# A change to a kernel

A Trainium2 kernel in Tile for eight cores. Each change is traced through the code before it is run; then its result is given, and at the end why.

## The inputs

From the reference program:

~~~python
D_MODEL = 1024
BATCH = 1
SEQ = 512
DEPTH = 1
CHUNK = 64
N_MEM = 256
EPS = 1e-6
A_HEADS = 16
A_KV_HEADS = 2
A_HEAD_DIM = 64
A_GROUP = A_HEADS // A_KV_HEADS
WINDOW = 128
WIN_CHUNKS = WINDOW // CHUNK
KEY_SPAN = WIN_CHUNKS * CHUNK
REL_BUCKETS = 32
REL_MAX_DIST = WINDOW
X_HEADS = 4
X_HEAD_DIM = 128
POOL_WINDOWS = (2, 4, 8, 16)
POOL_GROUPS = len(POOL_WINDOWS)
POOL_GROUP_DIM = 128
POOL_WIDTH = POOL_GROUPS * POOL_GROUP_DIM
N_BRANCH = 3
D_FF = -(-8 * D_MODEL // 768) * 256
A_Q = A_HEADS * A_HEAD_DIM
A_KV = A_KV_HEADS * A_HEAD_DIM
X_Q = X_HEADS * X_HEAD_DIM
IN_COLS = A_Q + 2 * A_KV + X_Q + POOL_WIDTH + N_BRANCH * D_MODEL
kernel_name = "hybrid_swa_sink_pool_memxattn_block"
_drawn_inputs = setup_float32
def setup_float32(seed: int = 0) -> dict:
    key = jax.random.key(0)
    ks = jax.random.split(key, 24)
    f32 = jnp.float32
    def nrm(k, shape, fan_in):
        return jax.random.normal(k, shape, f32) * (fan_in ** -0.5)
    def gain(k, shape):
        return jnp.ones(shape, f32) + 0.02 * jax.random.normal(k, shape, f32)
    L = DEPTH
    return {
        "x": jax.random.normal(ks[0], (BATCH, SEQ, D_MODEL), f32),
        "mem": jax.random.normal(ks[1], (BATCH, N_MEM, D_MODEL), f32),
        "norm_mix_pre": gain(ks[2], (L, D_MODEL)),
        "norm_mix_post": gain(ks[3], (L, D_MODEL)),
        "norm_mem": gain(ks[4], (L, D_MODEL)),
        "w_in": nrm(ks[5], (L, D_MODEL, IN_COLS), D_MODEL),
        "rel_bias": 0.1 * jax.random.normal(ks[6], (REL_BUCKETS, A_HEADS), f32),
        "attn_sinks": 0.5 * jax.random.normal(ks[7], (L, A_HEADS), f32),
        "w_mem_kv": nrm(ks[8], (L, D_MODEL, 2 * X_Q), D_MODEL),
        "w_pool_map": nrm(ks[9], (L, POOL_GROUPS, POOL_GROUP_DIM, POOL_GROUP_DIM), POOL_GROUP_DIM),
        "pool_scale": gain(ks[10], (L, POOL_WIDTH)),
        "w_branch_a": nrm(ks[11], (L, A_Q, D_MODEL), A_Q),
        "w_branch_x": nrm(ks[12], (L, X_Q, D_MODEL), X_Q),
        "w_branch_p": nrm(ks[13], (L, POOL_WIDTH, D_MODEL), POOL_WIDTH),
        "w_out": nrm(ks[14], (L, D_MODEL, D_MODEL), D_MODEL),
        "norm_ffn_pre": gain(ks[15], (L, D_MODEL)),
        "norm_ffn_post": gain(ks[16], (L, D_MODEL)),
        "w_ffn_gate": nrm(ks[17], (L, D_MODEL, D_FF), D_MODEL),
        "w_ffn_up": nrm(ks[18], (L, D_MODEL, D_FF), D_MODEL),
        "w_ffn_down": nrm(ks[19], (L, D_FF, D_MODEL), D_FF),
    }
def setup_float32(seed=0):
    import zlib
    import numpy as np
    out = dict(_drawn_inputs(seed))
    spreads = {}
    factors = {'norm_mix_pre': 3.073,
     'norm_mix_post': 3.653,
     'norm_mem': 8.0,
     'rel_bias': 14.997,
     'attn_sinks': 64.0,
     'pool_scale': 9.841,
     'norm_ffn_pre': 3.447,
     'norm_ffn_post': 51.976}
    for name, (base, spread) in spreads.items():
        noise = np.random.default_rng([zlib.crc32(name.encode()), seed]).standard_normal(out[name].shape)
        drawn = base * np.exp(spread * noise) if base else spread * noise
        out[name] = __import__('jax').numpy.asarray(drawn.astype(out[name].dtype))
    for name, factor in factors.items():
        out[name] = (out[name] * factor).astype(out[name].dtype)
    return out
def setup_inputs():
    return {k: jnp.asarray(v).astype(jnp.bfloat16) for k, v in setup_float32(0).items()}
~~~

## The kernel

This version passes the check below.

~~~python
from contextlib import ExitStack
import ml_dtypes
import numpy as np
import concourse.bass as bass
import concourse.tile as tile
from concourse import mybir
from concourse.libnrt import PhysicalAddress, get_dma_mask_from_physical, logical_to_physical_core_id
BF = mybir.dt.bfloat16
F32 = mybir.dt.float32
ACT = mybir.ActivationFunctionType
ALU = mybir.AluOpType
AX = mybir.AxisListType
GROUPS = [list(range(8))]
CORES = ("core_a", "core_b", "hbm")
QUARTER = ("core_b", "hbm")
def input_shard_spec():
    return {
        "w_mem_kv": (None, None, CORES),
        "w_branch_a": (None, None, QUARTER),
        "w_branch_x": (None, None, QUARTER),
        "w_branch_p": (None, None, QUARTER),
        "w_ffn_gate": (None, None, CORES),
        "w_ffn_up": (None, None, CORES),
        "w_ffn_down": (None, CORES, None),
    }
def _bucket(rel):
    nb, max_exact = 16, 8
    n = np.abs(rel)
    large = max_exact + (
        np.log(np.maximum(n, 1) / max_exact) / np.log(128 / max_exact) * (nb - max_exact)
    ).astype(np.int32)
    large = np.minimum(large, nb - 1)
    return (rel > 0).astype(np.int32) * nb + np.where(n < max_exact, n, large)
def _tables():
    rel = np.arange(-127, 65)
    m = np.zeros((128, 128 + 128 + 192 + 128 + 2), np.float32)
    m[:, 0:128] = np.eye(128)
    for h in range(2):
        for q in range(64):
            m[h * 64 + 63 - q, 128 + h * 64 + q] = 1.0
    m[_bucket(rel), 256 + np.arange(192)] = 8.0
    for k in range(4):
        m[k, 448 + (k % 2) * 64 : 448 + (k % 2) * 64 + 64] = 1.0
        m[k, 576 + k // 2] = 1.0
    i = np.arange(128)
    f = (i[:, None] // 4 == i[None, :] // 4).astype(np.float32)
    pc = np.zeros((8, 128, 262), np.float32)
    for r in range(8):
        w, j = r // 4, r % 4
        pc[r, :, 0 : j + 1] = 1.0
        pc[r, :, 4] = float(w)
        pc[r, :, 5] = 0.0 if w else -8e30
        pc[r, :, 6:] = 1.0 / np.minimum(np.arange(256) + 256 * w + 1, (2, 4, 8, 16)[j])
    return m, f, pc
def _sends(arm, targets):
    taken, res = 0, []
    rank = arm.logical % 8
    for r in targets:
        phys = logical_to_physical_core_id(arm.logical - rank + r, arm.node_id_4, trn_type="TRN2")
        free = get_dma_mask_from_physical(arm.pa.phys, phys) & ~taken
        engines = [e for e in range(16) if free >> e & 1][: 16 // len(targets)]
        assert len(engines) == 16 // len(targets)
        mask = sum(1 << e for e in engines)
        taken |= mask
        pa = PhysicalAddress.from_phys(phys)
        res.append((pa.rid, pa.pnc, mask))
    return res
def kernel(tc: tile.TileContext, ins: dict, outs: list) -> None:
    nc = tc.nc
    out = outs[0]
    m_np, f_np, pc_np = _tables()
    d_m = nc.inline_tensor(m_np.astype(ml_dtypes.bfloat16), "c_mats")
    d_f = nc.inline_tensor(f_np, "c_sums")
    d_pc = nc.inline_tensor(pc_np, "c_core")
    x = ins["x"][0]
    mem = ins["mem"][0]
    w_in = ins["w_in"][0].rearrange("(p k) c -> p k c", p=128)
    w_mkv = ins["w_mem_kv"][0].rearrange("(p k) c -> p k c", p=128)
    two = range(2)
    pid = nc.sync.partition_id()
    half, grp = pid // 4, pid % 4
    ppid = nc.gpsimd.partition_id()
    pgrp, pkv = ppid % 4, (ppid % 4) // 2
    es = ExitStack()
    with es:
        cst = es.enter_context(tc.sbuf_pool(name="cst", bufs=1))
        wts = es.enter_context(tc.sbuf_pool(name="wts", bufs=1))
        act = es.enter_context(tc.sbuf_pool(name="act", bufs=1))
        wrk = es.enter_context(tc.sbuf_pool(name="wrk", bufs=2))
        psm = es.enter_context(tc.psum_pool(name="psm", bufs=6))
        pst = es.enter_context(tc.psum_pool(name="pst", bufs=2))
        def mm_ps(shape=None, name="mm"):
            return psm.tile(shape or [128, 512], F32, name=name, tag="mm")
        def tp_ps(shape, name="tp"):
            return pst.tile(shape, BF, name=name, tag="tp")
        x_sb = act.tile([128, 3, 1024], BF, name="x_sb")
        mats = cst.tile([128, 578], BF, name="mats")
        ident, jrev = mats[:, 0:128], mats[:, 128:256]
        rows = cst.tile([9, 128], BF, name="rows")
        gains = cst.tile([128, 2, 8], BF, name="gains")
        rb = cst.tile([32, 4], BF, name="rb")
        sk = cst.tile([4, 1], BF, name="sk")
        mem_sb = act.tile([128, 2, 1024], BF, name="mem_sb")
        nc.scalar.dma_start(out=mem_sb[:, 0, :], in_=mem[0:128, :])
        nc.scalar.dma_start(out=mats[:], in_=d_m[:, :])
        nc.scalar.dma_start(out=gains[:, 0, :], in_=ins["norm_mix_pre"][0].rearrange("(p k) -> p k", p=128))
        nc.scalar.dma_start(out=gains[:, 1, :], in_=ins["norm_mem"][0].rearrange("(p k) -> p k", p=128))
        warm = cst.tile([128, 512], BF, name="warm")
        nc.vector.memset(warm[:], 0.0)
        first = cst.tile([128, 1], F32, name="first")
        nc.scalar.activation(first[:], warm[:, 0:1], ACT.Exp)
        for i in two:
            nc.sync.dma_start(out=x_sb[:, i, :], in_=x[bass.ds(half * 256 + 128 * i, 128), :])
        nc.sync.dma_start(out=x_sb[0:64, 2, :], in_=x[bass.ds(half * 192, 64), :])
        mhalf = cst.tile([128, 1], F32, name="mhalf")
        nc.gpsimd.memset(mhalf[:], -0.5)
        nc.gpsimd.dma_start(out=rb[:], in_=ins["rel_bias"][:, bass.ds(pgrp * 4, 4)])
        nc.gpsimd.dma_start(out=sk[:], in_=ins["attn_sinks"][:, bass.ds(pgrp * 4, 4)].rearrange("a b -> b a"))
        chain = []
        def paced(dst, src, depth=5):
            d = nc.sync.dma_start(out=dst, in_=src)
            if len(chain) >= depth:
                tc.add_manual_dep(
                    d.ins, chain[-depth].name,
                    mybir.DependencyInfo(mybir.DependencyClass.Sync, mybir.DependencyReason.DATA),
                )
            chain.append(d.ins)
        def load_w(name, src, c0, n):
            t = wts.tile([128, 8, n], BF, name=name)
            for kh in range(0, 8, 4 if n > 128 else 8):
                ks = slice(kh, kh + (4 if n > 128 else 8))
                paced(t[:, ks, :], src[:, ks, bass.ds(c0, n)])
            return t
        paced(mem_sb[:, 1, :], mem[128:256, :])
        wkv = load_w("wkv", w_in, 1024, 256)
        wq = load_w("wq", w_in, grp * 256, 256)
        payA = [act.tile([128, 256], BF, name=f"payA{s}") for s in two]
        evA = [act.tile([128, 4, 256], BF, name=f"evA{s}") for s in two]
        pay0 = act.tile([128, 512], BF, name="pay0")
        ev0 = act.tile([128, 4, 512], BF, name="ev0")
        payK = act.tile([128, 256], BF, name="payK")
        evK = act.tile([128, 2, 256], BF, name="evK")
        ypart = [act.tile([128, 1024], BF, name=f"yp{s}") for s in two]
        yrecv = [act.tile([64, 8, 256], BF, name=f"yr{s}") for s in two]
        h2p = [act.tile([128, 8, 32], BF, name=f"h2p{s}") for s in two]
        h2a = [act.tile([128, 8, 8, 32], BF, name=f"h2a{s}") for s in two]
        fpart = [[act.tile([128, 1024], BF, name=f"fp{s}{m}") for m in two] for s in two]
        frecv = [[act.tile([64, 8, 256], BF, name=f"fr{s}{m}") for m in two] for s in two]
        opay = [act.tile([128, 256], BF, name=f"op{s}") for s in two]
        oall = [act.tile([128, 8, 256], BF, name=f"oall{s}") for s in two]
        cc = es.enter_context(
            tc.collective(
                replica_groups=GROUPS,
                shared_outs=[ev0[:], evK[:]] + [t[:] for l in (evA, yrecv, h2a, *frecv, oall) for t in l],
                sems=16,
            )
        )
        sems = iter(cc.sems)
        def exchange(dst, src, **kw):
            sem = next(sems)
            inc = cc.remote_dma_broadcast_einops(dst, src, remote_sem=sem, **kw)
            cc.wait_inc(sem, inc, acquire=[dst])
        def direct(dst, src, targets, slot):
            sem = next(sems)
            for arm in tc.SwitchCoreId([mybir.EngineType.Pool], n=256):
                r = arm.logical % 8
                cc.remote_dma_fused(
                    [
                        bass.RemoteDMATransfer(
                            dma_engine_mask=mask,
                            srcs=[bass.Src(src)],
                            dsts=[bass.Dst(dst[:, slot(r), :], rid=rid, pnc=pnc, write_sem=sem.sem)],
                        )
                        for rid, pnc, mask in _sends(arm, targets(r))
                    ]
                )
            cc.wait_inc(sem, 16, acquire=[dst])
        def half_gather(dst, src):
            direct(dst, src, lambda r: range(r // 4 * 4, r // 4 * 4 + 4), lambda r: r % 4)
        E = mybir.EngineType
        es.enter_context(tc.manual_schedule(engines={E.PE, E.Activation, E.DVE, E.Pool, E.SP}))
        wps = mm_ps(name="warmps")
        def fill(n):
            for _ in range(n):
                nc.tensor.matmul(wps[:, 0:256], warm[:, 0:128], warm[:, 0:256], start=True, stop=True)
        fill(18)
        qblk = act.tile([128, 2, 4, 2, 64], BF, name="qblk")
        nc.vector.memset(qblk[:], 0.0)
        hT = act.tile([128, 8, 320], BF, name="hT")
        mT = act.tile([128, 8, 256], BF, name="mT")
        class Norm:
            def __init__(self, t, name):
                self.t, self.n, self.name = t, t.shape[0], name
                self.sq = act.tile([128, 2], F32, name=name + "_sq")
                self.ms = act.tile([128, 1], F32, name=name + "_ms")
                self.r = act.tile([128, 1], F32, name=name + "_r")
            def squares_act(self):
                n = self.n
                ja = wrk.tile([128, 1024], BF, name="jw", tag="jw")
                nc.scalar.activation(ja[0:n, :], self.t, ACT.Square, accum_out=self.sq[0:n, 0:1])
                self.both = False
            def squares(self):
                t, n, sq = self.t, self.n, self.sq
                self.both = True
                ja = wrk.tile([128, 512], BF, name="ja", tag="ja")
                jv = wrk.tile([128, 512], BF, name="jv", tag="jv")
                nc.scalar.activation(ja[0:n, :], t[:, 0:512], ACT.Square, accum_out=sq[0:n, 0:1])
                nc.vector.scalar_tensor_tensor(
                    jv[0:n, :], t[:, 512:1024], 1.0, t[:, 512:1024], ALU.mult, ALU.mult, accum_out=sq[0:n, 1:2]
                )
            def rstd(self):
                n, sq = self.n, self.sq
                if self.both:
                    nc.vector.tensor_scalar(self.ms[0:n, :], sq[0:n, 0:1], sq[0:n, 1:2], 1024e-6, ALU.add, ALU.add)
                else:
                    nc.vector.tensor_scalar(self.ms[0:n, :], sq[0:n, 0:1], 1024e-6, None, ALU.add)
                nc.gpsimd.tensor_tensor(self.r[0:n, :], self.ms[0:n, :], mhalf[0:n, :], ALU.pow)
            def scale(self):
                nc.vector.tensor_scalar(self.t, self.t, self.r[0 : self.n, :], None, ALU.mult)
            def transpose(self):
                t, n = self.t, self.n
                tv = t.rearrange("n (p k) -> n k p", k=8)
                self.tp = tp_ps([128, 8, n])
                for k in range(8):
                    nc.tensor.transpose(self.tp[:, k, :], tv[:, k, :], ident[0:n, 0:n])
            def evac(self, dst, gain, kd=4):
                n = self.n
                nc.vector.tensor_tensor(
                    dst[:, 0:kd, :], self.tp[:, 0:kd, :], gain[:, 0:kd].unsqueeze(2).to_broadcast([128, kd, n]),
                    ALU.mult,
                )
                for k in range(kd, 8):
                    nc.scalar.mul(dst[:, k, :], self.tp[:, k, :], gain[:, k : k + 1])
        X = [Norm(t, f"x{i}") for i, t in enumerate((x_sb[:, 0, :], x_sb[:, 1, :], x_sb[0:64, 2, :]))]
        M = [Norm(mem_sb[:, i, :], f"m{i}") for i in two]
        gpre = cst.tile([128, 8], F32, name="gpre")
        gmem = cst.tile([128, 8], F32, name="gmem")
        M[0].squares()
        M[0].rstd()
        X[0].squares()
        X[0].rstd()
        X[1].squares()
        fill(6)
        X[0].scale()
        X[0].transpose()
        X[1].rstd()
        ps = mm_ps([4, 192])
        nc.tensor.matmul(ps[:], rb[:], mats[0:32, 256:448], start=True, stop=True)
        fill(1)
        X[2].squares_act()
        M[0].scale()
        X[1].scale()
        X[1].transpose()
        X[2].rstd()
        nc.vector.tensor_scalar(gpre[:], gains[:, 0, :], 32.0, None, ALU.mult)
        X[0].evac(hT[:, :, 64:192], gpre)
        X[2].scale()
        X[2].transpose()
        bvec = cst.tile([4, 192], BF, name="bvec")
        nc.vector.tensor_copy(bvec[:], ps[:])
        X[1].evac(hT[:, :, 192:320], gpre)
        X[2].evac(hT[:, :, 0:64], gpre, 8)
        M[0].transpose()
        wkk = wts.tile([128, 8, 2, 64], BF, name="wkk")
        nc.gpsimd.tensor_copy(
            wkk[:], wkv[:, :, bass.ds(pkv * 64, 64)].unsqueeze(2).to_broadcast([128, 8, 2, 64])
        )
        wv = wts.tile([128, 8, 64], BF, name="wv")
        nc.gpsimd.tensor_copy(wv[:], wkv[:, :, bass.ds(pkv * 64 + 128, 64)])
        brev = cst.tile([128, 2, 128], BF, name="brev")
        for k in range(4):
            a, h = k // 2, k % 2
            src = bvec[k : k + 1, 0:64]
            eng = nc.gpsimd if k % 2 else nc.sync
            eng.dma_start(
                out=brev[h * 64 : (h + 1) * 64, a, :],
                in_=bass.AP(src.tensor, src.offset, [[192, 1], [1, 64], [1, 128]]),
            )
        wm = load_w("wm", w_mkv, 0, 128)
        pc = cst.tile([128, 262], F32, name="pc")
        paced(pc[:], d_pc[bass.ds(pid, 1), :, :].rearrange("a p f -> p (a f)"))
        poolm, keep, neg, inv = pc[:, 0:4], pc[:, 4:5], pc[:, 5:6], pc[:, 6:262]
        wpool = load_w("wpool", w_in, 1792 + grp * 128, 128)
        wmap = cst.tile([128, 128], BF, name="wmap")
        paced(wmap[:], ins["w_pool_map"][0][bass.ds(grp, 1), :, :].rearrange("a c d -> c (a d)"))
        wqx = load_w("wqx", w_in, 1280 + grp * 128, 128)
        wg = [load_w(f"wg{b}", w_in, 2304 + b * 1024 + grp * 256, 256) for b in range(3)]
        def load_b(name, src, nk):
            t = wts.tile([128, nk, 256], BF, name=name)
            for k in range(0, nk, 4):
                paced(t[:, k : k + 4, :], src.rearrange("(k p) c -> p k c", p=128)[:, k : k + 4, :])
            return t
        wba = load_b("wba", ins["w_branch_a"][0], 8)
        wbx = load_b("wbx", ins["w_branch_x"][0], 4)
        wbp = load_b("wbp", ins["w_branch_p"][0], 4)
        wout = wts.tile([128, 2, 1024], BF, name="wout")
        wov = ins["w_out"][0].rearrange("(k p) c -> p k c", p=128)
        paced(wout[:], wov[:, bass.ds(grp * 2, 2), :])
        quad = cst.tile([128, 128], F32, name="quad")
        paced(quad[:], d_f[:, :])
        gpost = cst.tile([128, 256], BF, name="gpost")
        gfpost = cst.tile([128, 256], BF, name="gfpost")
        def row_gain(t, g):
            paced(t[:], ins[g][0].rearrange("(q c) -> q c", q=4).unsqueeze(0).to_broadcast([32, 4, 256]))
        row_gain(gpost, "norm_mix_post")
        xo = [act.tile([128, 256], BF, name=f"xo{s}") for s in two]
        xv = x.rearrange("(w s r i) (q c) -> s w r (i q) c", w=2, s=2, r=8, q=4)
        for s in two:
            paced(xo[s][:], xv[s][:, bass.ds(pid, 1), :, :].rearrange("w r i c -> w (r i) c"))
        wfg = wts.tile([128, 8, 352], BF, name="wfg")
        wfu = wts.tile([128, 8, 352], BF, name="wfu")
        wfd = wts.tile([128, 3, 1024], BF, name="wfd")
        gv = ins["w_ffn_gate"][0].rearrange("(k p) c -> p k c", p=128)
        uv = ins["w_ffn_up"][0].rearrange("(k p) c -> p k c", p=128)
        for t, v in ((wfg, gv), (wfu, uv)):
            for kh in two:
                paced(t[:, kh * 4 : kh * 4 + 4, :], v[:, kh * 4 : kh * 4 + 4, :], 2)
        for f in range(3):
            n = 128 if f < 2 else 96
            paced(wfd[0:n, f, :], ins["w_ffn_down"][0][f * 128 : f * 128 + n, :], 2)
        row_gain(gfpost, "norm_ffn_post")
        kps = mm_ps([128, 320])
        for k in range(8):
            nc.tensor.matmul(
                kps[:], wkk[:, k, :, :].rearrange("p a b -> p (a b)"), hT[:, k, :], start=k == 0, stop=k == 7
            )
        sr = cst.tile([4, 2], BF, name="sr")
        nc.vector.tensor_tensor(sr[:], mats[0:4, 576:578], sk[:].to_broadcast([4, 2]), ALU.mult)
        sps = mm_ps([128, 2])
        nc.tensor.matmul(sps[:], mats[0:4, 448:576], sr[:], start=True, stop=True)
        M[1].squares()
        nc.vector.tensor_scalar(gmem[:], gains[:, 1, :], 32.0, None, ALU.mult)
        M[0].evac(mT[:, :, 0:128], gmem)
        M[1].rstd()
        bs = [cst.tile([128, 2, 2, 128], BF, name=f"bs{s}") for s in two]
        nc.gpsimd.tensor_copy(bs[0][:, :, 0, 64:128], brev[:, :, 64:128])
        nc.gpsimd.tensor_copy(bs[0][:, :, 1, :], brev[:])
        nc.gpsimd.tensor_scalar(bs[0][:, :, 0, 0:64], brev[:, :, 0:64], keep, neg, ALU.mult, ALU.add)
        nc.gpsimd.tensor_copy(bs[1][:], brev[:].unsqueeze(2).to_broadcast([128, 2, 2, 128]))
        kT = act.tile([128, 320], BF, name="kT")
        nc.vector.tensor_copy(kT[:], kps[:])
        nsink = cst.tile([128, 2, 2], F32, name="nsink")
        nc.vector.tensor_scalar(nsink[:], sps[:].unsqueeze(2).to_broadcast([128, 2, 2]), -1.0, None, ALU.mult)
        M[1].scale()
        for a in two:
            ps = mm_ps([128, 256])
            for k in range(8):
                nc.tensor.matmul(
                    ps[:], wq[:, k, a * 128 : (a + 1) * 128], hT[:, k, 64:320], start=k == 0, stop=k == 7
                )
            for h in two:
                hs = slice(h * 64, (h + 1) * 64)
                dst, src = qblk[hs, a, :, h, :], ps[hs, :].rearrange("p (c q) -> p c q", q=64)
                if h:
                    nc.vector.tensor_copy(dst, src)
                else:
                    nc.scalar.copy(dst, src)
        M[1].transpose()
        nc.gpsimd.dma_start(out=rows[0:8, :], in_=ins["norm_ffn_pre"][0].rearrange("(k p) -> k p", p=128))
        nc.gpsimd.dma_start(
            out=rows[8:9, :], in_=ins["pool_scale"][0][bass.ds(pgrp * 128, 128)].rearrange("(a p) -> a p", a=1)
        )
        p = [act.tile([128, 4, 128], BF, name=f"p{s}") for s in two]
        pT = [act.tile([128, 2, 2, 128], BF, name=f"pT{s}") for s in two]
        vt = act.tile([128, 4, 64], BF, name="vt")
        ns = nsink[:].rearrange("p a o -> p (a o)")
        class Window:
            def __init__(self, s):
                self.s = s
                self.nm, self.esk, self.den, self.rden = [
                    act.tile([128, 4], F32, name=f"{n}{s}") for n in ("nm", "esk", "den", "rden")
                ]
            def scores(self):
                s = self.s
                self.S = S = mm_ps([128, 4, 128], "S")
                nc.tensor.matmul(S[:], jrev, bs[s][:].rearrange("p a o k -> p (a o) k"), start=True, stop=False)
                for a in two:
                    for o in two:
                        c = 2 * s + o
                        nc.tensor.matmul(
                            S[:, 2 * a + o, :],
                            qblk[:, a, c, :, :].rearrange("p h q -> p (h q)"),
                            kT[:, 64 * c : 64 * c + 128],
                            start=False,
                            stop=a == 1 and o == 1,
                        )
            def maxes(self):
                nc.vector.tensor_reduce(self.nm[:], self.S[:], AX.X, ALU.max)
                nc.vector.scalar_tensor_tensor(self.nm[:], self.nm[:], -0.125, ns, ALU.mult, ALU.min)
                nc.vector.tensor_tensor(self.esk[:], self.nm[:], ns, ALU.subtract)
            def exps(self):
                for o in range(4):
                    nc.scalar.activation(
                        p[self.s][:, o, :], self.S[:, o, :], ACT.Exp, bias=self.nm[:, o : o + 1], scale=0.125,
                        accum_out=self.den[:, o : o + 1],
                    )
                nc.scalar.activation(self.esk[:], self.esk[:], ACT.Exp)
            def scale(self):
                nc.vector.tensor_tensor(self.den[:], self.den[:], self.esk[:], ALU.add)
                nc.vector.reciprocal(self.rden[:], self.den[:])
                for o in range(4):
                    po = p[self.s][:, o, :]
                    nc.vector.tensor_scalar(po, po, self.rden[:, o : o + 1], None, ALU.mult)
            def transpose(self):
                tp = tp_ps([128, 4, 128])
                for o in range(4):
                    nc.tensor.transpose(tp[:, o, :], p[self.s][:, o, :], ident)
                dst = pT[self.s][:].rearrange("p a o k -> p (a o) k")
                nc.vector.tensor_copy(dst[:, 0:2, :], tp[:, 0:2, :])
                nc.scalar.copy(dst[:, 2:4, :], tp[:, 2:4, :])
            def values(self):
                s = self.s
                O = mm_ps([128, 2, 2, 64], "O")
                for o in two:
                    for h in two:
                        nc.tensor.matmul(
                            O[h * 64 : (h + 1) * 64, :, o, :],
                            vt[:, 2 * s + o, :],
                            pT[s][:, :, o, h * 64 : (h + 1) * 64],
                            start=True,
                            stop=True,
                            tile_position=(0, 64 * h),
                        )
                nc.scalar.copy(payA[s][:], O[:].rearrange("p a o q -> p (a o q)"))
        W = [Window(s) for s in two]
        tg = act.tile([128, 3, 2, 256], BF, name="tg")
        def gate(b, ct):
            ps = mm_ps([128, 256])
            for k in range(8):
                nc.tensor.matmul(
                    ps[:], wg[b][:, k, ct * 128 : (ct + 1) * 128], hT[:, k, 64:320], start=k == 0, stop=k == 7
                )
            return lambda: nc.scalar.activation(tg[:, b, ct, :], ps[:], ACT.Tanh, scale=0.5)
        def project(w, n0):
            ps = mm_ps([128, 320 - n0])
            for k in range(8):
                nc.tensor.matmul(ps[:], w[:, k, :], hT[:, k, n0:320], start=k == 0, stop=k == 7)
            return ps
        W[0].scores()
        M[1].evac(mT[:, :, 128:256], gmem)
        W[0].maxes()
        W[1].scores()
        W[0].exps()
        W[1].maxes()
        kvps = mm_ps([128, 256])
        for k in range(8):
            nc.tensor.matmul(kvps[:], wm[:, k, :], mT[:, k, :], start=k == 0, stop=k == 7)
        nc.vector.tensor_copy(payK[:], kvps[:])
        direct(evK[:], payK[:], lambda r: ((r + 4) % 8, r), lambda r: r // 4)
        vps = mm_ps([128, 4, 64])
        for c in range(4):
            for k in range(8):
                nc.tensor.matmul(
                    vps[:, c, :], hT[:, k, 64 * c : 64 * c + 128], wv[:, k, :], start=k == 0, stop=k == 7
                )
        W[0].scale()
        nc.scalar.copy(vt[:], vps[:])
        W[1].exps()
        W[0].transpose()
        W[0].values()
        half_gather(evA[0][:], payA[0][:])
        pps = project(wpool, 48)
        xg = act.tile([128, 272], F32, name="xg")
        nc.scalar.mul(xg[:, 0:16], pps[:, 0:16], keep)
        nc.scalar.copy(xg[:, 16:272], pps[:, 16:272])
        W[1].scale()
        W[1].transpose()
        qps = project(wqx, 64)
        qxT = act.tile([128, 256], BF, name="qxT")
        nc.scalar.copy(qxT[:], qps[:])
        W[1].values()
        half_gather(evA[1][:], payA[1][:])
        sx = mm_ps([128, 2, 256], "sx")
        for i in two:
            nc.tensor.matmul(sx[:, i, :], qxT[:, i * 128 : (i + 1) * 128], evK[:, 0, :], start=True, stop=True)
        tpv = tp_ps([128, 2, 128])
        for i in two:
            nc.tensor.transpose(tpv[:, i, :], evK[:, 1, i * 128 : (i + 1) * 128], ident)
        g00 = gate(0, 0)
        xs = 128.0 ** -0.5
        nmx = act.tile([128, 2], F32, name="nmx")
        nc.vector.tensor_reduce(nmx[:], sx[:], AX.X, ALU.max)
        nc.vector.tensor_scalar(nmx[:], nmx[:], -xs, None, ALU.mult)
        px = act.tile([128, 2, 256], BF, name="px")
        sumx = act.tile([128, 2], F32, name="sumx")
        for i in two:
            nc.scalar.activation(
                px[:, i, :], sx[:, i, :], ACT.Exp, bias=nmx[:, i : i + 1], scale=xs, accum_out=sumx[:, i : i + 1]
            )
        g00()
        cur = xg
        for l in range(4):
            sh = 1 << l
            lo = 2 * sh - 1
            nxt = wrk.tile([128, 272], F32, name="pw", tag="pw")
            nc.vector.scalar_tensor_tensor(
                nxt[:, lo:272], cur[:, lo - sh : 272 - sh], poolm[:, l : l + 1], cur[:, lo:272], ALU.mult, ALU.add
            )
            cur = nxt
            if l == 2:
                rx = act.tile([128, 2], F32, name="rx")
                nc.vector.reciprocal(rx[:], sumx[:])
                for i in two:
                    nc.vector.tensor_scalar(px[:, i, :], px[:, i, :], rx[:, i : i + 1], None, ALU.mult)
        pm = wrk.tile([128, 256], F32, name="pm")
        nc.gpsimd.tensor_tensor(pm[:], cur[:, 16:272], inv, ALU.mult)
        pd = act.tile([128, 256], BF, name="pd")
        nc.gpsimd.tensor_tensor(pd[:], pm[:], xg[:, 16:272], ALU.subtract)
        mv = act.tile([128, 2, 128], BF, name="mv")
        nc.vector.tensor_copy(mv[:], tpv[:])
        tp = tp_ps([128, 2, 256])
        for m in two:
            for i in two:
                nc.tensor.transpose(tp[:, m, i * 128 : (i + 1) * 128], px[:, i, m * 128 : (m + 1) * 128], ident)
        pxT = act.tile([128, 2, 256], BF, name="pxT")
        nc.vector.tensor_copy(pxT[:], tp[:])
        g01 = gate(0, 1)
        ps = mm_ps([128, 256])
        for m in two:
            nc.tensor.matmul(ps[:], mv[:, m, :], pxT[:, m, :], start=m == 0, stop=m == 1)
        nc.vector.tensor_copy(pay0[:, 0:256], ps[:])
        tpg = tp_ps([128, 9])
        nc.tensor.transpose(tpg[:], rows[:], ident[0:9, 0:9])
        gffn = cst.tile([128, 9], F32, name="gffn")
        nc.vector.tensor_copy(gffn[:], tpg[:])
        pscale = gffn[:, 8:9]
        wps2 = mm_ps([128, 256])
        nc.tensor.matmul(wps2[:], wmap[:], pd[:], start=True, stop=True)
        nc.scalar.mul(pay0[:, 256:512], wps2[:], pscale)
        half_gather(ev0[:], pay0[:])
        g01()
        for b in (1, 2):
            for ct in two:
                gate(b, ct)()
        def gated(s, b, wb, nk):
            ps = mm_ps([128, 2, 128])
            for ct in two:
                for k in range(nk):
                    if b:
                        rhs = ev0[:, k, (b - 1) * 256 + 128 * s : (b - 1) * 256 + 128 * s + 128]
                    else:
                        rhs = evA[s][:, k // 2, (k % 2) * 128 : (k % 2) * 128 + 128]
                    nc.tensor.matmul(
                        ps[:, ct, :], wb[:, k, ct * 128 : (ct + 1) * 128], rhs, start=k == 0, stop=k == nk - 1
                    )
            gy = act.tile([128, 2, 128], F32, name=f"gy{s}{b}")
            nc.vector.scalar_tensor_tensor(
                gy[:], tg[:, b, :, 128 * s : 128 * s + 128], 1.0, ps[:], ALU.add, ALU.mult
            )
            return gy
        ga = [gated(s, 0, wba, 8) for s in two]
        fill(6)
        for s in two:
            gx = gated(s, 1, wbx, 4)
            nc.vector.tensor_tensor(gx[:], ga[s][:], gx[:], ALU.add)
            gp = gated(s, 2, wbp, 4)
            mg = act.tile([128, 2, 128], BF, name=f"mg{s}")
            nc.vector.tensor_tensor(mg[:], gx[:], gp[:], ALU.add)
            for hf in two:
                ps = mm_ps()
                for ct in two:
                    nc.tensor.matmul(
                        ps[:], mg[:, ct, :], wout[:, ct, hf * 512 : (hf + 1) * 512], start=ct == 0, stop=ct == 1
                    )
                dst = ypart[s][:, hf * 512 : (hf + 1) * 512]
                if hf:
                    nc.vector.tensor_copy(dst, ps[:])
                else:
                    nc.scalar.copy(dst, ps[:])
            exchange(yrecv[s][:], ypart[s][:], rearrange="R (S i) (q c) -> S (i q) R c", sizes={"q": 4})
        def row_sq(src, name, r0=0, n=128):
            rs = slice(r0, r0 + n)
            junk = wrk.tile([128, 256], BF, name="junk2", tag="junk2")
            ssq = act.tile([128, 1], F32, name=name + "_ssq")
            nc.scalar.activation(junk[rs, :], src, ACT.Square, accum_out=ssq[rs, :])
            return ssq
        def row_rstd(ssq, name, eps, r0=0, n=128):
            rs = slice(r0, r0 + n)
            tot = mm_ps([128, 1], "tot")
            nc.tensor.matmul(
                tot[rs, :], quad[rs, rs], ssq[rs, :], start=True, stop=True, **({} if n == 128 else {"tile_position": (r0, r0)})
            )
            ms = act.tile([128, 1], F32, name=name + "_ms")
            nc.vector.tensor_scalar(ms[rs, :], tot[rs, :], 1.0 / 1024, eps, ALU.mult, ALU.add)
            r = act.tile([128, 1], F32, name=name + "_r")
            nc.gpsimd.tensor_tensor(r[rs, :], ms[rs, :], mhalf[rs, :], ALU.pow)
            return r
        x1 = [act.tile([128, 256], F32, name=f"x1{s}") for s in two]
        class Own:
            def __init__(self, s):
                self.s = s
            def total(self):
                s = self.s
                self.ps = mm_ps([128, 256])
                for j in range(4):
                    for w in two:
                        nc.tensor.matmul(
                            self.ps[64 * w : 64 * w + 64, :],
                            ident[0:64, 0:64],
                            yrecv[s][:, 4 * w + j, :],
                            start=j == 0,
                            stop=j == 3,
                            tile_position=(0, 64 * w),
                        )
                self.r1 = row_rstd(row_sq(self.ps[:], f"r1{s}"), f"r1{s}", 4e-6)
            def residual(self):
                s = self.s
                t1 = act.tile([128, 256], F32, name=f"t1{s}")
                nc.vector.scalar_tensor_tensor(t1[:], self.ps[:], self.r1[:], gpost[:], ALU.mult, ALU.mult)
                nc.vector.tensor_tensor(x1[s][:], t1[:], xo[s][:], ALU.add)
            def rstd(self):
                self.r2 = row_rstd(row_sq(x1[self.s][:], f"r2{self.s}"), f"r2{self.s}", 1e-6)
            def send(self):
                s = self.s
                h2 = act.tile([128, 256], BF, name=f"h2{s}")
                nc.vector.tensor_scalar(h2[:], x1[s][:], self.r2[:], None, ALU.mult)
                tp = tp_ps([128, 2, 32, 4])
                for b in two:
                    nc.tensor.transpose(
                        tp[:, b, :, :].rearrange("p a b -> p (a b)"), h2[:, b * 128 : (b + 1) * 128], ident
                    )
                nc.vector.tensor_tensor(
                    h2p[s][:].rearrange("p (q b) t -> p b t q", q=4),
                    tp[:],
                    gffn[:, 0:8].rearrange("p (q b) -> p b q", q=4).unsqueeze(2).to_broadcast([128, 2, 32, 4]),
                    ALU.mult,
                )
                exchange(h2a[s][:], h2p[s][:], repeat="R p k t -> S p R k t")
        Y = [Own(s) for s in two]
        fill(2)
        Y[0].total()
        Y[0].residual()
        fill(2)
        Y[1].total()
        Y[0].rstd()
        Y[1].residual()
        fill(4)
        Y[0].send()
        fill(3)
        Y[1].rstd()
        fill(5)
        Y[1].send()
        fill(6)
        class Finish:
            def __init__(self, s, m):
                self.s, self.m, self.rs = s, m, slice(64 * m, 64 * m + 64)
            def total(self):
                s, m, rs = self.s, self.m, self.rs
                self.F = mm_ps([128, 256], "F")
                for r in range(8):
                    nc.tensor.matmul(
                        self.F[rs, :], ident[0:64, 0:64], frecv[s][m][:, r, :], start=r == 0, stop=r == 7,
                        tile_position=(0, 64 * m),
                    )
                self.ssq = row_sq(self.F[rs, :], f"r3{s}{m}", 64 * m, 64)
            def rstd(self):
                s, m = self.s, self.m
                self.r3 = row_rstd(self.ssq, f"r3{s}{m}", 4e-6, 64 * m, 64)
            def send(self):
                s, m, rs = self.s, self.m, self.rs
                t3 = act.tile([128, 256], F32, name=f"t3{s}{m}")
                nc.vector.scalar_tensor_tensor(t3[rs, :], self.F[rs, :], self.r3[rs, :], gfpost[rs, :], ALU.mult, ALU.mult)
                nc.vector.tensor_tensor(opay[s][rs, :], t3[rs, :], x1[s][rs, :], ALU.add)
                exchange(oall[s][rs, :, :], opay[s][rs, :], repeat="R p c -> S p R c")
                ov = out[0].rearrange("(w s r i) (q c) -> w s i q r c", w=2, s=2, r=8, q=4)
                nc.sync.dma_start(out=ov[m, s].rearrange("i q r c -> (i q) r c"), in_=oall[s][rs, :, :])
        FI = [[Finish(s, m) for m in two] for s in two]
        def hidden(s, uT, f, between=()):
            n = 128 if f < 2 else 96
            pg = mm_ps([128, 256], "pg")
            pu = mm_ps([128, 256], "pu")
            for wt, o in ((wfg, pg), (wfu, pu)):
                for k in range(8):
                    nc.tensor.matmul(
                        o[0:n, :], wt[:, k, f * 128 : f * 128 + n], h2a[s][:, :, k, :], start=k == 0, stop=k == 7
                    )
                if wt is wfg:
                    for b in between:
                        b()
            th = wrk.tile([128, 256], F32, name="th", tag="th")
            nc.scalar.activation(th[0:n, :], pg[0:n, :], ACT.Tanh, scale=0.5)
            sg = wrk.tile([128, 256], F32, name="sg", tag="sg")
            nc.vector.scalar_tensor_tensor(sg[0:n, :], th[0:n, :], 1.0, pg[0:n, :], ALU.add, ALU.mult)
            nc.vector.tensor_tensor(
                uT[0:n, f, :].rearrange("p (m s i) -> p s m i", m=2, s=8),
                sg[0:n, :].rearrange("p (s m i) -> p s m i", s=8, m=2),
                pu[0:n, :].rearrange("p (s m i) -> p s m i", s=8, m=2),
                ALU.mult,
            )
        def down(s, uT, m):
            for hf in two:
                ps = mm_ps()
                for f in range(3):
                    n = 128 if f < 2 else 96
                    nc.tensor.matmul(
                        ps[:],
                        uT[0:n, f, m * 128 : (m + 1) * 128],
                        wfd[0:n, f, hf * 512 : (hf + 1) * 512],
                        start=f == 0,
                        stop=f == 2,
                    )
                dst = fpart[s][m][:, hf * 512 : (hf + 1) * 512]
                if hf:
                    nc.scalar.copy(dst, ps[:])
                else:
                    nc.vector.tensor_copy(dst, ps[:])
            exchange(frecv[s][m][:], fpart[s][m][:], rearrange="R (S i) (q c) -> S (i q) R c", sizes={"q": 4})
        uT = [act.tile([128, 3, 256], BF, name=f"uT{s}") for s in two]
        for f in range(3):
            hidden(0, uT[0], f)
        down(0, uT[0], 0)
        down(0, uT[0], 1)
        hidden(1, uT[1], 0)
        FI[0][0].total()
        hidden(1, uT[1], 1, (FI[0][0].rstd,))
        FI[0][0].send()
        FI[0][1].total()
        hidden(1, uT[1], 2, (FI[0][1].rstd,))
        FI[0][1].send()
        down(1, uT[1], 0)
        down(1, uT[1], 1)
        fill(4)
        FI[1][0].total()
        FI[1][0].rstd()
        FI[1][0].send()
        fill(4)
        FI[1][1].total()
        FI[1][1].rstd()
        FI[1][1].send()
~~~

## The check

Each version is built for the chip and then run in the instruction-level simulator with its race detector on. The run must end, and the outputs must be finite and agree with the reference within bounds. A version can fail by a data race, a semaphore race, a deadlock, NaN or inf, wrong values, a read of memory that it has not written, or a refusal by the build. The simulator fills memory that was never written with NaN and refuses most reads of bytes that still belong to an earlier tile. Tile gives a tile its slot at its first write; tiles of one tag take their slots in the order in which the code first writes them, while other ready work may be reordered; a deadlock over slots is found when the kernel is built. The race detector takes semaphore waits and drains, with what follows from them, as order. Queue order serves between TensorE's matmuls and transposes, except in the row-tile case below; on another engine it does not order a compute instruction's write after an earlier compute instruction's read, whatever the distance. It also counts as data races, when nothing orders them, two engines on one PSUM bank and 32-partition quadrant, reads included; two matmuls from different row tiles of one tiling mode into one bank and quadrant; and two Pool instructions in which different Q7 cores both read or both write the same 16 partitions, the cores being counted from each operand's start partition. A wait on an engine's compute instruction covers its earlier compute instructions. Most reads of SBUF or PSUM bytes last written under another tensor's name are refused, padding included.

## Change 1, to the kernel above

~~~diff
--- before.py
+++ after.py
@@ -217,20 +217,26 @@
                 nc.gpsimd.tensor_tensor(self.r[0:n, :], self.ms[0:n, :], mhalf[0:n, :], ALU.pow)
             def scale(self):
                 nc.vector.tensor_scalar(self.t, self.t, self.r[0 : self.n, :], None, ALU.mult)
-            def transpose(self):
+            def transpose(self, pool=None):
                 t, n = self.t, self.n
                 tv = t.rearrange("n (p k) -> n k p", k=8)
-                self.tp = tp_ps([128, 8, n])
+                self.tp = psm.tile([128, 8, n], BF, name="tpm", tag="mm") if pool else tp_ps([128, 8, n])
                 for k in range(8):
                     nc.tensor.transpose(self.tp[:, k, :], tv[:, k, :], ident[0:n, 0:n])
-            def evac(self, dst, gain, kd=4):
+            def evac(self, dst, gain, kd=4, rest=None):
                 n = self.n
                 nc.vector.tensor_tensor(
                     dst[:, 0:kd, :], self.tp[:, 0:kd, :], gain[:, 0:kd].unsqueeze(2).to_broadcast([128, kd, n]),
                     ALU.mult,
                 )
-                for k in range(kd, 8):
-                    nc.scalar.mul(dst[:, k, :], self.tp[:, k, :], gain[:, k : k + 1])
+                if rest is not None and kd < 8:
+                    rest.tensor_tensor(
+                        dst[:, kd:8, :], self.tp[:, kd:8, :], gain[:, kd:8].unsqueeze(2).to_broadcast([128, 8 - kd, n]),
+                        ALU.mult,
+                    )
+                else:
+                    for k in range(kd, 8):
+                        nc.scalar.mul(dst[:, k, :], self.tp[:, k, :], gain[:, k : k + 1])
         X = [Norm(t, f"x{i}") for i, t in enumerate((x_sb[:, 0, :], x_sb[:, 1, :], x_sb[0:64, 2, :]))]
         M = [Norm(mem_sb[:, i, :], f"m{i}") for i in two]
         gpre = cst.tile([128, 8], F32, name="gpre")
@@ -246,21 +252,22 @@
         X[1].rstd()
         ps = mm_ps([4, 192])
         nc.tensor.matmul(ps[:], rb[:], mats[0:32, 256:448], start=True, stop=True)
-        fill(1)
+        fill(2)
         X[2].squares_act()
         M[0].scale()
         X[1].scale()
         X[1].transpose()
+        fill(5)
         X[2].rstd()
         nc.vector.tensor_scalar(gpre[:], gains[:, 0, :], 32.0, None, ALU.mult)
         X[0].evac(hT[:, :, 64:192], gpre)
         X[2].scale()
-        X[2].transpose()
+        X[2].transpose(psm)
+        fill(4)
         bvec = cst.tile([4, 192], BF, name="bvec")
         nc.vector.tensor_copy(bvec[:], ps[:])
         X[1].evac(hT[:, :, 192:320], gpre)
         X[2].evac(hT[:, :, 0:64], gpre, 8)
-        M[0].transpose()
         wkk = wts.tile([128, 8, 2, 64], BF, name="wkk")
         nc.gpsimd.tensor_copy(
             wkk[:], wkv[:, :, bass.ds(pkv * 64, 64)].unsqueeze(2).to_broadcast([128, 8, 2, 64])
@@ -288,25 +295,26 @@
         def load_b(name, src, nk):
             t = wts.tile([128, nk, 256], BF, name=name)
             for k in range(0, nk, 4):
-                paced(t[:, k : k + 4, :], src.rearrange("(k p) c -> p k c", p=128)[:, k : k + 4, :])
+                paced(t[:, k : k + 4, :], src.rearrange("(k p) c -> p k c", p=128)[:, k : k + 4, :], 2)
             return t
         wba = load_b("wba", ins["w_branch_a"][0], 8)
         wbx = load_b("wbx", ins["w_branch_x"][0], 4)
         wbp = load_b("wbp", ins["w_branch_p"][0], 4)
         wout = wts.tile([128, 2, 1024], BF, name="wout")
         wov = ins["w_out"][0].rearrange("(k p) c -> p k c", p=128)
-        paced(wout[:], wov[:, bass.ds(grp * 2, 2), :])
+        for k in two:
+            paced(wout[:, k, :], wov[:, bass.ds(grp * 2 + k, 1), :].rearrange("p a c -> p (a c)"), 2)
         quad = cst.tile([128, 128], F32, name="quad")
-        paced(quad[:], d_f[:, :])
+        paced(quad[:], d_f[:, :], 2)
         gpost = cst.tile([128, 256], BF, name="gpost")
         gfpost = cst.tile([128, 256], BF, name="gfpost")
         def row_gain(t, g):
-            paced(t[:], ins[g][0].rearrange("(q c) -> q c", q=4).unsqueeze(0).to_broadcast([32, 4, 256]))
+            paced(t[:], ins[g][0].rearrange("(q c) -> q c", q=4).unsqueeze(0).to_broadcast([32, 4, 256]), 2)
         row_gain(gpost, "norm_mix_post")
         xo = [act.tile([128, 256], BF, name=f"xo{s}") for s in two]
         xv = x.rearrange("(w s r i) (q c) -> s w r (i q) c", w=2, s=2, r=8, q=4)
         for s in two:
-            paced(xo[s][:], xv[s][:, bass.ds(pid, 1), :, :].rearrange("w r i c -> w (r i) c"))
+            paced(xo[s][:], xv[s][:, bass.ds(pid, 1), :, :].rearrange("w r i c -> w (r i) c"), 2)
         wfg = wts.tile([128, 8, 352], BF, name="wfg")
         wfu = wts.tile([128, 8, 352], BF, name="wfu")
         wfd = wts.tile([128, 3, 1024], BF, name="wfd")
@@ -324,6 +332,7 @@
             nc.tensor.matmul(
                 kps[:], wkk[:, k, :, :].rearrange("p a b -> p (a b)"), hT[:, k, :], start=k == 0, stop=k == 7
             )
+        M[0].transpose(psm)
         sr = cst.tile([4, 2], BF, name="sr")
         nc.vector.tensor_tensor(sr[:], mats[0:4, 576:578], sk[:].to_broadcast([4, 2]), ALU.mult)
         sps = mm_ps([128, 2])
@@ -406,8 +415,7 @@
                 for o in range(4):
                     nc.tensor.transpose(tp[:, o, :], p[self.s][:, o, :], ident)
                 dst = pT[self.s][:].rearrange("p a o k -> p (a o) k")
-                nc.vector.tensor_copy(dst[:, 0:2, :], tp[:, 0:2, :])
-                nc.scalar.copy(dst[:, 2:4, :], tp[:, 2:4, :])
+                nc.vector.tensor_copy(dst, tp[:])
             def values(self):
                 s = self.s
                 O = mm_ps([128, 2, 2, 64], "O")
@@ -437,8 +445,8 @@
                 nc.tensor.matmul(ps[:], w[:, k, :], hT[:, k, n0:320], start=k == 0, stop=k == 7)
             return ps
         W[0].scores()
-        M[1].evac(mT[:, :, 128:256], gmem)
         W[0].maxes()
+        M[1].evac(mT[:, :, 128:256], gmem, 4, nc.gpsimd)
         W[1].scores()
         W[0].exps()
         W[1].maxes()
@@ -454,20 +462,20 @@
                     vps[:, c, :], hT[:, k, 64 * c : 64 * c + 128], wv[:, k, :], start=k == 0, stop=k == 7
                 )
         W[0].scale()
+        W[1].exps()
         nc.scalar.copy(vt[:], vps[:])
-        W[1].exps()
+        pps = project(wpool, 48)
         W[0].transpose()
         W[0].values()
         half_gather(evA[0][:], payA[0][:])
-        pps = project(wpool, 48)
         xg = act.tile([128, 272], F32, name="xg")
         nc.scalar.mul(xg[:, 0:16], pps[:, 0:16], keep)
         nc.scalar.copy(xg[:, 16:272], pps[:, 16:272])
         W[1].scale()
-        W[1].transpose()
         qps = project(wqx, 64)
         qxT = act.tile([128, 256], BF, name="qxT")
         nc.scalar.copy(qxT[:], qps[:])
+        W[1].transpose()
         W[1].values()
         half_gather(evA[1][:], payA[1][:])
         sx = mm_ps([128, 2, 256], "sx")
~~~

### Trace

1. Hunks in order.
- `Norm.transpose(pool=None)`: with a pool, `self.tp` becomes a bf16 tile of `psm`, tag "mm", instead of one of `pst`, tag "tp".
- `Norm.evac(..., rest=None)`: with `rest`, columns kd..7 go through one `rest.tensor_tensor` instead of four ScalarE multiplies.
- Norm sequence: `fill(2)`, `fill(5)`, `fill(4)`; `X[2].transpose(psm)`; the early `M[0].transpose()` goes.
- Loads: `paced` depth 2 on the branch weights, `wout` (now two DMAs), `quad`, the row gains and `xo`.
- `M[0].transpose(psm)` placed after the `kps` matmuls.
- `Window.transpose`: one VectorE copy of all of `tp` into `pT`.
- `M[1].evac(mT[:, :, 128:256], gmem, 4, nc.gpsimd)`, after `W[0].maxes()`.
- `W[1].exps()` before the `vt` copy; `pps` before `W[0].transpose()`; `W[1].transpose()` after the `qxT` copy.

2. Bank sizes of the new `psm` tiles. X[2] has n = 64, so [128, 8, 64] bf16 is 8·64·2 = 1024 B per partition. M[0] has n = 128, giving 8·128·2 = 2048 B, exactly one 2 KiB bank. The tag's largest tile was already 512 fp32 = 2048 B, so no slot grows. PSUM stays at 6 + 2 = 8 banks.

3. Can the extra "mm" tiles lock the slots? First writes run: `wps`, `ps` (rel bias), X[2] `tpm`, `kps`, M[0] `tpm`, `sps`. That is six slots, with `wps` kept to the end by the later `fill` calls. The next, `wq` a=0, needs the `ps` slot, which `nc.vector.tensor_copy(bvec[:], ps[:])` gives back; that copy is written before the `kps` matmuls. `wq` a=1 takes X[2]'s slot, freed by `X[2].evac(hT[:, :, 0:64], gpre, 8)`, whose only reader is VectorE because kd = 8. W[0]'s `S` takes the `kps` slot, freed by the `kT` copy, which the scores need anyway. W[1]'s `S` takes M[0]'s slot, freed by `M[0].evac` on VectorE and ScalarE, both earlier in their queues. Each release precedes the claim in code order, so no cycle arises here.

4. The moved PE order further on. `kvps` takes `sps`, freed by the `nsink` operation. `vps` takes `wq` a=0 and `pps` takes a=1, both freed by the `qblk` copies. `O` of W[0] takes W[0]'s `S`, freed by `W[0].exps()`, written well before. `qps` takes W[1]'s `S`, freed by `W[1].exps()`, now ahead of the `vt` copy. W[1]'s `O` takes `kvps`, freed by the `payK` copy. The moved `pps` needs only `hT` and `wpool`. No wait points forward.

5. The "tp" tag. With two slots the order is now X[0], X[1], M[1], W[0], W[1]. M[1] follows `X[0].evac`; W[0]'s transpose needs X[1]'s slot, freed by `X[1].evac`; W[1]'s needs M[1]'s, freed once `M[1].evac` has read it. That evacuation stands before `W[1].scores()`, so slot order alone is satisfied. Its readers still have to be looked at.

6. `M[0].transpose(psm)` moved: who writes its input, and who reads its output? `M[0].scale()` is still issued before `X[1].scale()`. The read, `M[0].evac(mT[:, :, 0:128], gmem)`, comes after the transpose in the new text. `rest` is None there, so the original ScalarE loop runs. The bytes are written under the right name before their first read.

7. The loads. `wout[:, k, :]` is [128, 1024] and its source, `wov[:, bass.ds(grp * 2 + k, 1), :]` flattened, is [128, 1024]. For grp = 3, k = 1 the index is 7 of 8, in range. Depth 2 makes each such DMA depend on the second one back in `chain`, an earlier instruction of the same list, so nothing depends on a later DMA. The values loaded are unchanged.

8. `Window.transpose`: `dst` is [128, 4, 128] bf16 and `tp[:]` the same shape; VectorE reads PSUM legally and writes SBUF. The dropped ScalarE copy only covered rows 2:4, which the one copy now fills. `values()` reads `pT` after it.

9. The new operand on GpSimd. In `M[1].evac(..., 4, nc.gpsimd)`, kd = 4 and `rest` is not None, so the branch `rest is not None and kd < 8` is taken. It emits on Pool a `tensor_tensor` with output `mT[:, 4:8, 128:256]` (SBUF), in1 the broadcast `gmem[:, 4:8]` (SBUF), and in0 `self.tp[:, 4:8, :]`. Where does `self.tp` live? The call `M[1].transpose()` is unchanged and passes no pool, so `tp_ps([128, 8, n])` returns `pst.tile(...)`, and `pst` is `tc.psum_pool(name="pst", bufs=2)`. So in0 is PSUM. The Trainium skill's PSUM page says GpSimd has no read or write port to PSUM, and that an operation there with a PSUM operand fails the compiler back end's verifier. Does anything redirect it? `rest` is the concrete engine `nc.gpsimd`, not an engine left for Tile to choose, and no copy to SBUF stands between. The question stays open against the code: the instruction is illegal.

10. Other Pool traffic in the kernel, for comparison: the `pow` reads `ms` and `mhalf`, the `bs` operations read `brev` and `pc`, and the pooling operations read `cur`, `inv`, `pm` and `xg`. All are SBUF tiles, so this evacuation is the sole Pool instruction with a PSUM operand.

11. Weighing. Steps 3 to 5 leave no slot cycle, and steps 6 to 8 no wrong read or value. Step 9 is certain on every schedule and is met before any simulated instruction runs: the kernel should be refused for a GpSimd operand in PSUM.

Verdict before the run: the build refuses it (chance of passing: 2 in 100).

### Result

The version was refused by the build.

~~~text
ValueError: I-464 (InstTensorTensor): ins[0], tensor 'tp_429', is in PSUM, which the Pool engine (nc.gpsimd) cannot read or write, and the compiler refuses it. Issue this instruction on nc.vector or nc.scalar, or give it a tensor in SBUF
~~~

## Trying a fix

Step 9 found this fault. The message's `InstTensorTensor` is the `rest.tensor_tensor` that `M[1].evac(..., 4, nc.gpsimd)` issues, and `ins[0]`, tensor 'tp_429', is its `self.tp[:, 4:8, :]`. A repair can supply an engine that reads PSUM; `nc.vector` keeps the batched form and spares ScalarE.

~~~diff
--- before.py
+++ after.py
@@ -447,5 +447,5 @@
         W[0].scores()
         W[0].maxes()
-        M[1].evac(mT[:, :, 128:256], gmem, 4, nc.gpsimd)
+        M[1].evac(mT[:, :, 128:256], gmem, 4, nc.vector)
         W[1].scores()
         W[0].exps()
~~~

VectorE may read `self.tp` in PSUM, and `gmem` stays its only SBUF input. Both halves of the evacuation then stand in VectorE's queue between `W[0].maxes()` and `W[1].maxes()`, and neither waits on later work. No tile or bank is added. The refusal hid every simulated step, so a fault in the moved transposes or the deeper DMA pacing could still appear; the slot order recounted in steps 3 to 5 speaks against one. Chance of passing: 90 in 100.

The patched version passed the check.

The run confirms that the build accepts the `rest` branch with `nc.vector` and that the values agree; the patched version was not run on a chip. The patch cures the fault and adds no order beyond VectorE's queue, giving up only the hand-over to Pool. Leaving `rest` out, so that `nc.scalar.mul` takes columns 4 to 7, is another place to mend. The forecast calls the DMA pacing "deeper", but the changed calls of `paced` pass 2 where they took the default `depth=5`, which itself stays, so fewer loads may be in flight.

## Why change 1 failed

The deciding rule is in the Trainium skill's PSUM page: GpSimd can neither read nor write PSUM, while VectorE and ScalarE can do both. A named engine is not rerouted. Before the change `evac` issued only `nc.vector.tensor_tensor` and `nc.scalar.mul` on `self.tp`, so no Pool instruction met the PSUM tile.

On a chip. The build refuses this version, so no program exists and nothing reaches a chip.

The trace in hindsight. The forecast was right. Step 9 decided it: it followed `self.tp` to `pst` through the unchanged `M[1].transpose()` and found a concrete Pool engine reading it. Step 10's conclusion holds as well: no other Pool instruction has a PSUM operand. Its list leaves out the `wkk` and `wv` copies, which read `wkv` in SBUF, and the `memset` of `mhalf`, also in SBUF.

The refusal itself tests none of steps 3 to 8. The patched version changes one argument and keeps every other hunk, with the first-write orders on "mm" and "tp" as traced, so its pass bears out the slot, load and copy steps together under the check. That includes step 5's place for the release of M[1]'s "tp" slot, with both readers now on VectorE. No hunk was run alone, and no second fault appeared.

To carry over. When a change passes an engine as an argument or moves an evacuation onto `nc.gpsimd`, trace each operand back to the pool that allocated it; a PSUM tile as an input or output of a Pool instruction is refused.
